# A change to a kernel

A Trainium2 kernel in Tile. Each change is traced through the code before it is run; then its result is given, and at the end why.

## The inputs

From the reference program:

~~~python
D_MODEL = 1024
BATCH = 1
SEQ = 1024
DEPTH = 2
DEC_BATCH = 8
DEC_SEQ = 4
PAST_LEN = 1024
PAGE_SIZE = 128
H_A = 4
DK_A = 32
DV_A = 64
RET_CHUNK = 128
RET_THETA = 10000.0
H_B = 8
KV_B = 2
G_B = H_B // KV_B
HD_B = 64
WINDOW = 128
ROPE_THETA = 500000.0
ROT_B = HD_B // 4
W_C = 256
POOL_WINDOWS = (2, 4, 8, 16)
N_POOL = 4
GC = W_C // N_POOL
POOL_HIST = 15
H_D = 4
DK_D = 64
DV_D = 64
HGRN_CHUNK = 16
W_A = H_A * DV_A
W_B = H_B * HD_B
W_D = H_D * DV_D
N_BRANCH = 4
BRANCH_WIDTHS = (W_A, W_B, W_C, W_D)
W_MIX = W_A + W_B + W_C + W_D
IN_WIDTHS = (
    H_A * DK_A, H_A * DK_A, W_A, W_A,
    H_B * HD_B, KV_B * HD_B, KV_B * HD_B, W_B,
    W_C, W_C,
    H_D * DK_D, H_D * DK_D, W_D, W_D,
    N_BRANCH * D_MODEL,
)
D_IN = sum(IN_WIDTHS)
EPS = 1e-6
kernel_name = "hybrid_gated_parallel_decoder_step"
_drawn_inputs = setup_inputs
def setup_inputs(seed: int = 0) -> dict:
    key = jax.random.key(seed)
    ks = jax.random.split(key, 17)
    def nrm(k, shape, s):
        return jax.random.normal(k, shape, jnp.float32) * s
    return {
        "x_prompt": nrm(ks[0], (BATCH, SEQ, D_MODEL), 1.0),
        "x_sample": nrm(ks[1], (DEC_BATCH, DEC_SEQ, D_MODEL), 1.0),
        "state_ret": nrm(ks[2], (DEPTH, DEC_BATCH, H_A, DK_A, DV_A), 0.5),
        "cache_swa_k": nrm(ks[3], (DEPTH, DEC_BATCH, WINDOW, KV_B, HD_B), 1.0),
        "cache_swa_v": nrm(ks[4], (DEPTH, DEC_BATCH, WINDOW, KV_B, HD_B), 1.0),
        "state_pool": nrm(ks[5], (DEPTH, DEC_BATCH, POOL_HIST, W_C), 1.0),
        "state_hgrn": nrm(ks[6], (DEPTH, DEC_BATCH, H_D, DK_D, DV_D), 0.5),
        "w_in": nrm(ks[7], (DEPTH, D_MODEL, D_IN), D_MODEL ** -0.5),
        "w_branch": nrm(ks[8], (DEPTH, W_MIX, D_MODEL), (W_MIX // N_BRANCH) ** -0.5),
        "w_out": nrm(ks[9], (DEPTH, D_MODEL, D_MODEL), D_MODEL ** -0.5),
        "g_pre": 1.0 + nrm(ks[10], (DEPTH, D_MODEL), 0.1),
        "g_post": 1.0 + nrm(ks[11], (DEPTH, D_MODEL), 0.1),
        "attn_sink": nrm(ks[12], (DEPTH, H_B), 0.5),
        "w_pool": nrm(ks[13], (DEPTH, N_POOL, GC, GC), GC ** -0.5),
        "pool_scale": 1.0 + nrm(ks[14], (DEPTH, W_C), 0.1),
        "g_hgrn": 1.0 + nrm(ks[15], (DEPTH, W_D), 0.1),
        "lower_bounds": nrm(ks[16], (DEPTH, H_D * DK_D), 0.1),
    }
def setup_inputs(seed=0):
    import zlib
    import numpy as np
    out = dict(_drawn_inputs(seed))
    spreads = {}
    factors = {'attn_sink': 8.0}
    for name, (base, spread) in spreads.items():
        noise = np.random.default_rng([zlib.crc32(name.encode()), seed]).standard_normal(out[name].shape)
        drawn = base * np.exp(spread * noise) if base else spread * noise
        out[name] = __import__('jax').numpy.asarray(drawn.astype(out[name].dtype))
    for name, factor in factors.items():
        out[name] = (out[name] * factor).astype(out[name].dtype)
    return out
~~~

## The kernel

This version passes the check below. Parts that the changes do not touch are left out, as marked.

~~~python
import math
from contextlib import ExitStack
import numpy as np
import concourse.bass as bass
import concourse.tile as tile
from concourse import mybir
F32 = mybir.dt.float32
F32R = mybir.dt.float32r
U8 = mybir.dt.uint8
AF = mybir.ActivationFunctionType
ALU = mybir.AluOpType
AX = mybir.AxisListType
DEPTH = 2
DM = 1024
SEQ = 1024
NB = 8
NS = 4
T = SEQ + NB * NS
KT = DM // 128
CH = [(0, 400), (400, 400), (800, 256)]
EPS = 1e-6
NEG = -1e30
RD, RA, RB = 1.4, 0.8, 1.0
T_QD, T_FD, T_ID, T_UC, T_ZC, T_QA, T_KA, T_VA, T_ZD, T_QB, T_KB, T_VB, T_ZA, T_ZB, T_G = (
    0, 2, 4, 6, 8, 10, 11, 12, 14, 16, 20, 21, 22, 24, 28)
BR_NK = {"A": 2, "B": 4, "C": 2, "D": 2}
BR_OFF = {"A": 0, "B": 2, "C": 6, "D": 8}
BR_IDX = {"A": 0, "B": 1, "C": 2, "D": 3}
def build(tc, nc, I, O):
    ctx = ExitStack()
    with ctx, tc.manual_schedule(engines={mybir.EngineType.PE}):
        _build(ctx, tc, nc, I, O)
def _build(ctx, tc, nc, I, O):
    cp = ctx.enter_context(tc.tile_pool(name="cp", bufs=1))
    vp = ctx.enter_context(tc.tile_pool(name="vp", bufs=17))
    np_ = ctx.enter_context(tc.tile_pool(name="np", bufs=5))
    wp = ctx.enter_context(tc.tile_pool(name="wp", bufs=11))
    hp = ctx.enter_context(tc.tile_pool(name="hp", bufs=10))
    wt = ctx.enter_context(tc.tile_pool(name="wt", bufs=2))
    sm = ctx.enter_context(tc.tile_pool(name="sm", bufs=14))
    pp = ctx.enter_context(tc.tile_pool(name="pp", bufs=3, space=bass.MemoryType.PSUM))
    pm = ctx.enter_context(tc.tile_pool(name="pm", bufs=5, space=bass.MemoryType.PSUM))
    dr = ctx.enter_context(tc.tile_pool(name="dr", bufs=1, space=bass.MemoryType.DRAM))
    def V(dt=F32, name="v"):
        return vp.tile([128, 2, T], dt, tag="v", name=name)
    def N(n=400, dt=F32, name="n"):
        return np_.tile([128, n], dt, tag="n", name=name)
    def W(shape=(128, 512), dt=F32, name="w"):
        return wp.tile(list(shape), dt, tag="w", name=name)
    def H(shape=(128, 256), dt=F32, name="h"):
        return hp.tile(list(shape), dt, tag="h", name=name)
    def S(n, name="s"):
        return sm.tile([128, n], F32, tag="s", name=name)
    def PP(shape, name="ps"):
        return pp.tile(list(shape), F32, tag="p", name=name)
    def PM(shape, name="pq"):
        return pm.tile(list(shape), F32, tag="m", name=name)
    mm = nc.tensor.matmul
    vec = nc.vector
    act = nc.scalar
    gp = nc.gpsimd
    dma = nc.sync.dma_start
    ident = cp.tile([128, 128], F32, name="ident")
    blk1 = cp.tile([128, 128], F32R, name="blk1")
    blk1f = blk1.bitcast(F32)
    one = cp.tile([128, 128], F32, name="one")
    eps = cp.tile([128, 1], F32, name="eps")
    lvm = cp.tile([128, 4, 64], U8, name="lvm")
    dma(ident, I["ident"])
    lvf = W((128, 256), F32, "lvf")
    dma(lvf, I["lvm"].rearrange("p a b -> p (a b)"))
    vec.tensor_copy(lvm.rearrange("p a b -> p (a b)"), lvf)
    b0 = W((128, 128), F32, "b0")
    dma(b0, I["blk"])
    vec.memset(eps, EPS)
    vec.memset(one, 1.0)
    vec.tensor_copy(blk1, b0)
    lbt = cp.tile([128, 2, DEPTH], F32, name="lbt")
    lb = cp.tile([128, DEPTH, 2], F32, name="lb")
    omlb = cp.tile([128, DEPTH, 2], F32, name="omlb")
    dma(lbt, I["lower"])
    for p in range(2):
        mx = S(1, "lbm")
        vec.tensor_reduce(mx, lbt[:, p, :], axis=AX.X, op=ALU.max, negate=True)
        ex = S(DEPTH, "lbe")
        act.activation(ex, lbt[:, p, :], AF.Exp, bias=mx)
        su = S(1, "lbs")
        vec.tensor_reduce(su, ex, axis=AX.X, op=ALU.add)
        vec.reciprocal(su, su)
        vec.tensor_scalar(ex, ex, su, None, op0=ALU.mult)
        for l in range(1, DEPTH):
            vec.tensor_add(ex[:, l:l + 1], ex[:, l:l + 1], ex[:, l - 1:l])
        for l in range(DEPTH):
            vec.tensor_sub(lb[:, l, p:p + 1], ex[:, l:l + 1], ex[:, 0:1])
    vec.tensor_scalar(omlb, lb, -1.0, 1.0, op0=ALU.mult, op1=ALU.add)
    gpre = cp.tile([128, DEPTH, KT], F32, name="gpre")
    gpost = cp.tile([128, DEPTH, KT], F32, name="gpost")
    psc = cp.tile([128, DEPTH, 2], F32, name="psc")
    ghg = cp.tile([128, DEPTH, 2], F32, name="ghg")
    sink = cp.tile([128, DEPTH, 8], F32, name="sink")
    sinks = cp.tile([128, DEPTH, 2], F32, name="sinks")
    for t_, n_ in ((gpre, "gpre"), (gpost, "gpost"), (psc, "psc"), (ghg, "ghg"), (sink, "sink"), (sinks, "sinks")):
        dma(t_, I[n_])
    bm = cp.tile([32, 8], F32, name="bm")
    dma(bm, I["bm"])
    xmid = dr.tile([128, KT, T], F32, name="xmid")
    oA = dr.tile([128, DEPTH, 2, T], F32, name="oA")
    weights = {}
    wseq, wpos, wnext = [], {}, [0]
    def plan_w(key, src, n):
        wpos[key] = len(wseq)
        wseq.append((key, src, n))
    def load_w(key, src, n):
        if n <= 512:
            raw, hi, lo = W((128, n), F32, "br"), W((128, n), F32R, "bh"), W((128, n), F32R, "bl")
        else:
            raw = wt.tile([128, n], F32, tag="r", name="wr", bufs=1)
            hi = wt.tile([128, n], F32R, tag="h", name="wh", bufs=2)
            lo = wt.tile([128, n], F32R, tag="l", name="wl", bufs=2)
        dma(raw, src)
        act.copy(hi, raw)
        vec.tensor_sub(lo, raw, hi.bitcast(F32))
        weights[key] = (hi.rearrange("p (k m) -> p k m", m=128), lo.rearrange("p (k m) -> p k m", m=128))
    def prefetch(n):
        while wnext[0] < min(n, len(wseq)):
            load_w(*wseq[wnext[0]])
            wnext[0] += 1
    def get_w(key):
        prefetch(wpos[key] + 1)
        return weights.pop(key)
    def mm3(ps, w, n, hi, lo, nk):
        whi, wlo = w
        for k in range(nk):
            mm(ps, whi[:, k, :], hi(k), start=(k == 0), stop=False)
            mm(ps, whi[:, k, :], lo(k), start=False, stop=False)
            mm(ps, wlo[:, k, :], hi(k), start=False, stop=(k == nk - 1))
    def split(dhi, dlo, src):
        act.copy(dhi, src)
        vec.tensor_sub(dlo, src, dhi.bitcast(F32))
    def rms_rstd(ssum, n):
        ps = PM((128, n), "msps")
        mm(ps, one, ssum, start=True, stop=True)
        act.activation(ssum, ps, AF.Sqrt, bias=eps, scale=1.0 / DM)
        vec.reciprocal(ssum, ssum)
    def norm_stats(n, xk):
        ssum = N(n, F32, "ssum")
        for k in range(KT):
            if k == 0:
                act.activation(ssum, xk(k), AF.Square)
            else:
                sq = N(n, F32, "sq")
                act.activation(sq, xk(k), AF.Square)
                vec.tensor_add(ssum, ssum, sq)
            if k % 2:
                yield
        rms_rstd(ssum, n)
        return ssum
    def norm_apply(l, c, xk, rs, hT):
        c0, n = CH[c]
        for k in range(KT):
            xs = xk(k)
            (gp if k % 2 else vec).tensor_mul(xs, xs, rs)
            hi = hT[0][k // 2][:, k % 2, c0:c0 + n]
            lo = hT[1][k // 2][:, k % 2, c0:c0 + n]
            g = gpre[:, l, k:k + 1]
            act.activation(hi, xs, AF.Copy, scale=g)
            vec.scalar_tensor_tensor(lo, xs, g, hi.bitcast(F32), op0=ALU.mult, op1=ALU.subtract)
            if k % 2:
                yield
    def new_hT():
        return ([V(F32R, "hhi") for _ in range(4)], [V(F32R, "hlo") for _ in range(4)])
    def kview(tiles, c0, n):
        return lambda k: tiles[k // 2][:, k % 2, c0:c0 + n]
    class Layer:
        pass
    def w_in_src(l, t):
        return I["w_in"][l, t]
    def w_br_src(l, i, m):
        o, k = BR_OFF[i], BR_NK[i]
        return I["w_br"][l, m][:, o * 128:(o + k) * 128]
    def swap_rope(raw, dst, tab, mask, n):
        sh = N(n, F32, "ropesh")
        vec.stream_shuffle(sh, raw, mask)
        gp.tensor_mul(sh, sh, tab[:, 1, :])
        vec.tensor_mul(dst, raw, tab[:, 0, :])
        vec.tensor_add(dst, dst, sh)
    MASK_A = [(i + 16) % 32 for i in range(32)]
    MASK_B = [8 + i for i in range(8)] + [i for i in range(8)] + list(range(16, 32))
    def head_norm(src, g):
        prev = None
        items = [(p, c0, n) for p in range(2) for c0, n in CH]
        for it in items + [None]:
            if prev is not None:
                (p, c0, n), sq = prev
                v = src[:, p, c0:c0 + n]
                ps = PM((128, n), "hn")
                mm(ps, blk1f, sq, start=True, stop=True)
                act.activation(sq, ps, AF.Sqrt, bias=eps, scale=1.0 / 64)
                vec.reciprocal(sq, sq)
                if g is None:
                    vec.tensor_mul(v, v, sq)
                else:
                    vec.scalar_tensor_tensor(v, v, g[p], sq, op0=ALU.mult, op1=ALU.mult)
            if it is not None:
                p, c0, n = it
                sq = W((128, n), F32, "hsq")
                act.activation(sq, src[:, p, c0:c0 + n], AF.Square)
                prev = (it, sq)
            yield
    def mix_D(l, Q, F, VT):
        SBD = H((128, 2, 128), F32, "SBD")
        sc = [H((128, 2, 128), F32, f"scD{i}") for i in range(2)]
        gp.memset(SBD, 0.0)
        for t in sc:
            gp.memset(t, 0.0)
        LV = (4, 8, 16, 32)
        def delta_prep(Qj, Fj, K, nb):
# ... lines 218 to 227 left out
            for p in range(2):
# ... lines 229 to 234 left out
                prl = W((128, nb * 10), F32R, "prl")
                split(prh, prl, pr.rearrange("p n s -> p (n s)"))
                prs.append((prh, prl))
            return prs
        def delta_mm(prs, nb):
            out = []
            for prh, prl in prs:
                ps = PM((128, nb, 10), "dps")
                psf = ps.rearrange("p n s -> p (n s)")
                mm(psf, blk1, prh, start=True, stop=False)
                mm(psf, blk1, prl, start=False, stop=True)
                out.append(ps)
            return out
        def delta_out(pss, Vj, nb):
            v4 = Vj.rearrange("p a (n f) -> p a n f", f=4)
            tmps = []
            for p, ps in enumerate(pss):
                tmp = W((128, nb, 10), F32, "dtmp")
                o = 0
# ... lines 254 to 261 left out
        def double(P, Sx, h, n):
            Pv = P.rearrange("p a (n f) -> p (a n) f", f=2 * h)
            Sv = Sx.rearrange("p a (n f) -> p (a n) f", f=2 * h)
            nb = 2 * n // (2 * h)
            vec.tensor_mul(Sv[:, :, 0:h], Sv[:, :, 0:h], Pv[:, :, 2 * h - 1:2 * h].to_broadcast([128, nb, h]))
            vec.tensor_mul(Pv[:, :, h:2 * h], Pv[:, :, h:2 * h], Pv[:, :, h - 1:h].to_broadcast([128, nb, h]))
        class Chunk:
            pass
        def views(s0, n):
            return Q[:, :, s0:s0 + n], F[:, :, s0:s0 + n], VT[:, :, s0:s0 + n]
        def prep1(j):
            c = Chunk()
            c.j = j
            c.Q, c.F, c.V = views(128 * j, 128)
            c.K = H((128, 2, 128), F32, "Kd")
            c.P = H((128, 2, 128), F32, "Pd")
            c.S = H((128, 2, 128), F32, "Sd")
            vec.tensor_scalar(c.K, c.F, -1.0, 1.0, op0=ALU.mult, op1=ALU.add)
            gp.tensor_copy(c.P, c.F)
            gp.memset(c.S, 1.0)
            c.pr = delta_prep(c.Q, c.F, c.K, 32)
            return c
# ... lines 284 to 302 left out
        def scores(c):
# ... lines 304 to 310 left out
            Y = [PM((128, 2, 64), f"Y{i}") for i in range(2)]
# ... lines 312 to 330 left out
            act.copy(c.kdn, tp[:, 1])
        def outs(c):
            j = c.j
            ops = PM((128, 2, 128), "opsD")
# ... lines 335 to 376 left out
        K = H((128, 2, 32), F32, "Kd")
        P = H((128, 2, 32), F32, "Pd")
# ... lines 379 to 424 left out
    def mix_C(l, U, CX):
        inv = H((128, 2, 16), F32, "invc")
        iw = H((128, 2), F32, "invw")
        dma(inv, I["invc"])
        dma(iw, I["invw"])
        wb = H((128, 2, 128), F32, "wpool")
        gp.memset(wb, 0.0)
        for t in range(2):
            for g in range(2):
                dma(wb[64 * g:64 * g + 64, t, 64 * g:64 * g + 64], I["w_pool"][l, 2 * t + g])
        dma(O["pool_p"][l], U[:, :, SEQ - 15:SEQ])
        ext = H((128, 2, 8, 16), F32, "ext_h")
        dma(ext[:, :, :, 1:16], I["st_pool"][l])
        yield
        for t in range(2):
            X, Y = CX[:, 0, :], CX[:, 1, :]
            u = U[:, t, :]
            ex = H((128, 8, 20), F32, "ext")
            vec.memset(ex[:, :, 0:1], 0.0)
            vec.tensor_copy(ex[:, :, 1:16], ext[:, t, :, 1:16])
            vec.tensor_copy(ex[:, :, 16:20], u[:, SEQ:T].rearrange("p (b t) -> p b t", t=4))
            dma(O["pool_s"][l, :, t], ex[:, :, 5:20])
            xs, ys = H((128, 8, 20), F32, "xs"), H((128, 8, 20), F32, "ys")
            def dbl(dst, src, sh, sl):
                vec.tensor_add(dst[sl, sh:SEQ], src[sl, sh:SEQ], src[sl, 0:SEQ - sh])
                vec.tensor_copy(dst[sl, 0:sh], src[sl, 0:sh])
            def dbs(dst, src, sh, lo, sl):
                vec.tensor_add(dst[sl, :, lo:20], src[sl, :, lo:20], src[sl, :, lo - sh:20 - sh])
            a, lo_, hi_ = slice(0, 128), slice(0, 64), slice(64, 128)
            dbl(X, u, 1, a)
            dbs(xs, ex, 1, 1, a)
            if t == 0:
                dbl(Y, X, 2, hi_)
                dbs(ys, xs, 2, 3, hi_)
            else:
                dbl(Y, X, 2, a)
                dbs(ys, xs, 2, 3, a)
                yield
                dbl(X, Y, 4, a)
                dbs(xs, ys, 4, 7, a)
                dbl(Y, X, 8, hi_)
                dbs(ys, xs, 8, 15, hi_)
            yield
            for sl, src, srs in ((lo_, X, xs), (hi_, Y, ys)):
                i16 = W((128, 16), F32, "i16")
                vec.tensor_mul(i16[sl], src[sl, 0:16], inv[sl, t, :])
                vec.tensor_sub(X[sl, 0:16], i16[sl], u[sl, 0:16])
                vec.scalar_tensor_tensor(X[sl, 16:SEQ], src[sl, 16:SEQ], iw[sl, t:t + 1], u[sl, 16:SEQ],
                                         op0=ALU.mult, op1=ALU.subtract)
                vec.scalar_tensor_tensor(X[sl, SEQ:T].rearrange("p (b t) -> p b t", t=4), srs[sl, :, 16:20],
                                         iw[sl, t:t + 1], ex[sl, :, 16:20], op0=ALU.mult, op1=ALU.subtract)
            yield
            for c0, n in CH:
                ps = PM((128, n), "psC")
                mm(ps, wb[:, t, :], X[:, c0:c0 + n], start=True, stop=True)
                act.activation(u[:, c0:c0 + n], ps, AF.Copy, scale=psc[:, l, t:t + 1])
            yield
    def mix_A(l, QK, VT):
# ... lines 483 to 488 left out
        SBD = H((128, 256), F32, "SBDA")
# ... lines 490 to 494 left out
        def prep(j):
            c = Chunk()
            c.j, s0 = j, 128 * j
            c.V, c.q, c.k = VT[:, :, s0:s0 + 128], QK[:, 0, s0:s0 + 128], QK[:, 1, s0:s0 + 128]
            for h in range(4):
                sl = slice(32 * h, 32 * h + 32)
                gp.tensor_copy(qb[sl, h, :], c.q[sl])
            c.qd = H((128, 128), F32, "qdA")
            gp.tensor_mul(c.qd, c.q, qk[:, 0, :])
            return c
        def scores(c):
# ... lines 506 to 516 left out
            vec.tensor_mul(c.kdn, tps[:, 2, :], qk[:, 1, :])
        def outs(c):
            j = c.j
            kvp = PM((128, 256), "kvA")
# ... lines 521 to 610 left out
        mx = S(ng, "mx")
        o = 0
        for ps, s in zip(ps_list, S_list):
# ... lines 614 to 618 left out
        vec.tensor_tensor(mx, mx, sk, op=ALU.max)
# ... lines 620 to 636 left out
    def mix_B(l, QB, KV):
# ... lines 638 to 670 left out
        def scores(u):
            u.S, pss = [], []
            for pr in range(2):
                ps = PM((128, 2, u.nk), "spsB")
                for g in range(2):
                    mm(ps[:, g, :], u.Q[pr][:, g, :], u.K[0], start=True, stop=False)
                    mm(ps[:, g, :], u.Q[pr][:, g, :], u.K[1], start=False, stop=True)
                pss.append(ps)
                u.S.append(W((128, 2, u.nk), F32, "SB"))
            softmax(pss, u.S, msk[:, 256 - u.nk:256], sink[:, l, 4 * u.kv:4 * u.kv + 4], 128, u.nk)
        def trans(u):
            u.PT = []
            for hf in range(u.nk // 128):
                tp = PM((128, 4, 128), "ptp")
                for g in range(4):
                    nc.tensor.transpose(tp[:, g, :], u.S[g // 2][:, g % 2, hf * 128:hf * 128 + 128], ident)
                PT = W((128, 512), F32, "PT")
                if hf:
                    act.copy(PT, tp.rearrange("p g q -> p (g q)"))
                else:
                    vec.tensor_copy(PT, tp.rearrange("p g q -> p (g q)"))
                u.PT.append(PT)
        def outs(us):
            u = us[0]
            s0 = 128 * u.j
            ops = PM((128, 4, 128), "opsB")
            for hf in range(u.nk // 128):
                for kv in range(2):
                    sl = slice(64 * kv, 64 * kv + 64)
                    mm(ops[sl].rearrange("p g q -> p (g q)"),
                       KV[:, 1, u.k0 + hf * 128:u.k0 + hf * 128 + 128][:, sl], us[kv].PT[hf],
                       start=(hf == 0), stop=(hf == u.nk // 128 - 1))
            act.copy(QB[0][:, :, s0:s0 + 128], ops[:, 0:2, :])
            vec.tensor_copy(QB[1][:, :, s0:s0 + 128], ops[:, 2:4, :])
        us = []
        for t in range(16 + 4):
            if t >= 5 and t % 2:
                outs(us[t - 5:t - 3])
            if 3 <= t < 19:
                trans(us[t - 3])
# ... lines 711 to 723 left out
        tp = PM((32, 128), "vsp")
        nc.tensor.transpose(tp, vts[:, 1, :], ident)
        vns = H((32, 128), F32, "vns")
        act.copy(vns, tp)
# ... lines 728 to 737 left out
        for kv in range(2):
            sl = slice(64 * kv, 64 * kv + 64)
            ps = PM((128, 2, 132), "spsBs")
            for b in range(NB):
                r = 32 * (b % 4)
                mm(ps[r:r + 32, b // 4, :], qs[sl, b // 2].rearrange("p g t -> p (g t)"), Ks[sl, b, :],
                   start=True, stop=True)
            Sx = W((128, 2, 132), F32, "SBs")
            sk = sinks[:, l, kv:kv + 1].to_broadcast([128, 2])
            softmax([ps], [Sx], mks, sk, 128, 132)
            pn = H((128, 2, 8, 4), F32, "pn")
# ... lines 749 to 754 left out
        for Sx, pn in Ss:
            tc_ = PM((128, 2, 128), "ptcs")
            tn = PM((32, 2, 128), "ptns")
            for hf in range(2):
                nc.tensor.transpose(tc_[:, hf, :], Sx[:, hf, 0:128], ident)
                nc.tensor.transpose(tn[:, hf, :], pn[:, hf].rearrange("p b t -> p (b t)"), ident)
            PTc = H((128, 2, 128), F32, "PTc")
            PTn = H((32, 2, 128), F32, "PTn")
# ... lines 763 to 767 left out
        for kv in range(2):
            sl = slice(64 * kv, 64 * kv + 64)
            PTc, PTn = PTs[kv]
            for hf in range(2):
                mm(osp[sl, hf, :], vns[:, sl], PTn[:, hf, :], start=True, stop=False)
                for r in range(4):
                    b = 4 * hf + r
                    mm(osp[sl, hf, 32 * r:32 * r + 32], Vs[:, b, sl], PTc[:, hf, 32 * r:32 * r + 32],
                       start=False, stop=(r == 3))
        ov = osp.rearrange("p f (a r g c t) -> p (f a) r g c t", a=2, r=2, g=4, c=2)
        for r2 in range(2):
            for g in range(4):
                dst = QB[g // 2][:, g % 2, SEQ:T].rearrange("p (x r t) -> p x r t", r=2, t=4)
                vec.tensor_copy(dst[:, :, r2, :], ov[:, :, r2, g, r2, :])
        yield
    side = []
    phase = [0.0]
    def step():
        while side:
            try:
                next(side[0])
                return
            except StopIteration:
                side.pop(0)
    def pump(rate=1.0):
        phase[0] += rate
        while phase[0] >= 1.0:
            step()
            phase[0] -= 1.0
    def drain(g=None):
        while side and (g is None or g in side):
            step()
    def unit(L, w, consume, c):
        c0, n = CH[c]
        ps = PP((128, n), "pj")
        mm3(ps, w, n, kview(L.hT[0], c0, n), kview(L.hT[1], c0, n), KT)
        consume(ps, c0, n)
    def proj(L, l, t, consume, rate=1):
        w = get_w(("in", l, t))
        prefetch(wpos["in", l, t] + 2)
        for c in range(3):
            unit(L, w, consume, c)
            pump(rate)
    def proj_first(L, l, ts, consumes, gens, rate):
        ws = [get_w(("in", l, t)) for t in ts]
        side.extend(gens)
        for c in range(3):
            drain(gens[c])
            for w, f in zip(ws, consumes):
                unit(L, w, f, c)
                pump(rate)
        prefetch(wpos["in", l, ts[-1]] + 2)
    def z_phase(L, l, i, tbase, o_of, Y, rate):
        nk = BR_NK[i]
        for t in range(nk):
            def cons(ps, c0, n, t=t):
                sg = N(n, F32, "zsg")
                act.activation(sg, ps, AF.Sigmoid)
                vec.tensor_mul(sg, ps, sg)
                gp.tensor_mul(sg, sg, o_of(t, c0, n))
                split(Y[0][t // 2][:, t % 2, c0:c0 + n], Y[1][t // 2][:, t % 2, c0:c0 + n], sg)
            proj(L, l, tbase + t, cons, rate)
    def gates(L, l, i, Y, first, last, rate):
        nk = BR_NK[i]
        for m in range(KT):
            if first and m % 2 == 0:
                L.acc.append(V(F32, "acc"))
            acc = L.acc[m // 2][:, m % 2, :]
            t = T_G + 8 * BR_IDX[i] + m
            w = get_w(("in", l, t))
            prefetch(wpos["in", l, t] + 2)
            if nk == 2:
                w, wb = [x[:, 0:KT] for x in w], [x[:, KT:KT + 2] for x in w]
            else:
                wb = get_w(("br", l, i, m))
                prefetch(wpos["br", l, i, m] + 3)
            for c0, n in CH:
                ps = PP((128, n), "gt")
                mm3(ps, w, n, kview(L.hT[0], c0, n), kview(L.hT[1], c0, n), KT)
                sg = N(n, F32, "gsg")
                act.activation(sg, ps, AF.Sigmoid)
                pb = PM((128, n), "gb")
                mm3(pb, wb, n, kview(Y[0], c0, n), kview(Y[1], c0, n), nk)
                a = acc[:, c0:c0 + n]
                if first:
                    vec.tensor_mul(a, pb, sg)
                else:
                    vec.tensor_mul(sg, pb, sg)
                    if last:
                        vec.tensor_add(a, a, sg)
                    else:
                        gp.tensor_add(a, a, sg)
                pump(rate)
    def newY(nk):
        h = max(1, nk // 2)
        return ([V(F32R, "yhi") for _ in range(h)], [V(F32R, "ylo") for _ in range(h)])
    def plan(l):
        tiles = lambda t, n: [plan_w(("in", l, t + i), w_in_src(l, t + i), 1024) for i in range(n)]
        def g(i):
            for m in range(KT):
                t = T_G + 8 * BR_IDX[i] + m
                if BR_NK[i] == 2:
                    plan_w(("in", l, t), I["w_g" + i][l, m], 1280)
                else:
                    tiles(t, 1)
                    plan_w(("br", l, i, m), I["w_brB"][l, m], 512)
        tiles(T_UC, 2)
        tiles(T_QD, 6)
        tiles(T_ZC, 2)
        g("C")
        tiles(T_QA, 4)
        tiles(T_ZD, 2)
        g("D")
        tiles(T_QB, 6)
        tiles(T_ZA, 2)
        g("A")
        tiles(T_ZB, 4)
        g("B")
    def post(l, c, outs, ssum, stats):
        last = l == DEPTH - 1
        c0, n = CH[c]
        xsrc = I["x"] if l == 0 else xmid
        yield
        rms_rstd(ssum, n)
        yield
        s2 = None if last else N(n, F32, "ssum")
        add = vec if c == 2 else gp
        for m in range(KT):
            xt = N(n, F32, "xt")
            dma(xt, xsrc[:, m, c0:c0 + n])
            vec.scalar_tensor_tensor(outs[m], outs[m], gpost[:, l, m:m + 1], ssum, op0=ALU.mult, op1=ALU.mult)
            add.tensor_add(outs[m], outs[m], xt)
            dma((O["y"] if last else xmid)[:, m, c0:c0 + n], outs[m])
            if not last:
                if m == 0:
                    act.activation(s2, outs[m], AF.Square)
                else:
                    act.activation(xt, outs[m], AF.Square)
                    add.tensor_add(s2, s2, xt)
            if m % 2:
                yield
        if not last:
            yield
            rms_rstd(s2, n)
            stats[c] = s2
    def layer(l, hT, gens):
        L = Layer()
        L.hT = hT
        L.acc = []
        def c_qd(t):
            def f(ps, c0, n):
                sg = N(n, F32, "qsg")
                act.activation(sg, ps, AF.Sigmoid)
                vec.tensor_mul(Q[:, t, c0:c0 + n], ps, sg)
            return f
        def c_fd(t):
            def f(ps, c0, n):
                sg = N(n, F32, "fsg")
                act.activation(sg, ps, AF.Sigmoid)
                vec.tensor_scalar(F[:, t, c0:c0 + n], sg, omlb[:, l, t:t + 1], lb[:, l, t:t + 1],
                                  op0=ALU.mult, op1=ALU.add)
            return f
        def c_copy(dst):
            def f(ps, c0, n):
                act.copy(dst[:, c0:c0 + n], ps)
            return f
        def c_rope(dst, tab, mask, scale=None):
            def f(ps, c0, n):
                raw = N(n, F32, "roperaw")
                act.activation(raw, ps, AF.Copy, scale=1.0 if scale is None else scale)
                swap_rope(raw, dst[:, c0:c0 + n], tab[:, :, c0:c0 + n], mask, n)
            return f
        def load_oA(t, c0, n):
            o = N(n, F32, "oAl")
            dma(o, oA[:, l, t, c0:c0 + n])
            return o
        U, CX = V(F32, "U"), V(F32, "CX")
        proj_first(L, l, [T_UC, T_UC + 1], [c_copy(U[:, t, :]) for t in range(2)], gens, 4)
        gC = mix_C(l, U, CX)
        side.append(gC)
        Q, F, VD = V(F32, "Q"), V(F32, "F"), V(F32, "VD")
        for t in range(2):
            proj(L, l, T_QD + t, c_qd(t))
        for t in range(2):
            proj(L, l, T_FD + t, c_fd(t))
        for t in range(2):
            proj(L, l, T_ID + t, c_copy(VD[:, t, :]))
        drain()
        side.append(mix_D(l, Q, F, VD))
        Y = newY(2)
        z_phase(L, l, "C", T_ZC, lambda t, c0, n: U[:, t, c0:c0 + n], Y, RD)
        gates(L, l, "C", Y, True, False, RD)
        drain()
        tabA = V(F32, "tabA")
        dma(tabA, I["ropeA"])
        QK, VA = V(F32, "QK"), V(F32, "VA")
        proj(L, l, T_QA, c_rope(QK[:, 0, :], tabA, MASK_A))
        proj(L, l, T_KA, c_rope(QK[:, 1, :], tabA, MASK_A))
        for t in range(2):
            proj(L, l, T_VA + t, c_copy(VA[:, t, :]))
        side.append(mix_A(l, QK, VA))
        Y = newY(2)
        z_phase(L, l, "D", T_ZD, lambda t, c0, n: VD[:, t, c0:c0 + n], Y, RA)
        gates(L, l, "D", Y, False, False, RA)
        drain()
        tabB = V(F32, "tabB")
        dma(tabB, I["ropeB"])
        QB, KV = [V(F32, "QB0"), V(F32, "QB1")], V(F32, "KV")
        for g in range(4):
            proj(L, l, T_QB + g, c_rope(QB[g // 2][:, g % 2, :], tabB, MASK_B, scale=0.125))
        proj(L, l, T_KB, c_rope(KV[:, 0, :], tabB, MASK_B))
        proj(L, l, T_VB, c_copy(KV[:, 1, :]))
        side.append(mix_B(l, QB, KV))
        Y = newY(2)
        z_phase(L, l, "A", T_ZA, load_oA, Y, RB)
        gates(L, l, "A", Y, False, False, RB)
        drain()
        Y = newY(4)
        z_phase(L, l, "B", T_ZB, lambda t, c0, n: QB[t // 2][:, t % 2, c0:c0 + n], Y, 1)
        gates(L, l, "B", Y, False, True, 1)
        mT = ([V(F32R, "mhi") for _ in range(4)], [V(F32R, "mlo") for _ in range(4)])
        def conv(c):
            c0, n = CH[c]
            for m in range(KT):
                split(mT[0][m // 2][:, m % 2, c0:c0 + n], mT[1][m // 2][:, m % 2, c0:c0 + n],
                      L.acc[m // 2][:, m % 2, c0:c0 + n])
                yield
        last = l == DEPTH - 1
        side.append(conv(0))
        drain()
        wo = []
        def load_out(m):
            if m % 2 == 0:
                wo.append((V(F32R, "wohi"), V(F32R, "wolo")))
            hi, lo = (x.rearrange("p a b -> p (a b)")[:, 1024 * (m % 2):1024 * (m % 2) + 1024] for x in wo[-1])
            for h in range(2):
                sl = slice(512 * h, 512 * h + 512)
                raw = W((128, 512), F32, "wor")
                dma(raw, I["w_out"][l, m][:, sl])
                act.copy(hi[:, sl], raw)
                vec.tensor_sub(lo[:, sl], raw, hi[:, sl].bitcast(F32))
        def wo_view(m):
            return [x.rearrange("p a b -> p (a b)")[:, 1024 * (m % 2):1024 * (m % 2) + 1024].rearrange(
                "p (k m) -> p k m", m=128) for x in wo[m // 2]]
        ov = V(F32, "outv")[:, :, :].rearrange("p a b -> p (a b)")
        allouts, stats = [], {}
        load_out(0)
        for c, (c0, n) in enumerate(CH):
            drain()
            if c < 2:
                side.append(conv(c + 1))
            if c:
                side.append(post(l, c - 1, outs, ssum, stats))
            ssum = N(n, F32, "ossum")
            outs = []
            for m in range(KT):
                if c == 0 and m + 1 < KT:
                    load_out(m + 1)
                ps = PP((128, n), "ot")
                mm3(ps, wo_view(m), n, kview(mT[0], c0, n), kview(mT[1], c0, n), KT)
                if c == 0 and m < 5:
                    om = ov[:, m * n:(m + 1) * n]
                elif c < 2:
                    om = W((128, n), F32, "om")
                else:
                    om = H((128, n), F32, "om")
                act.copy(om, ps)
                if m == 0:
                    act.activation(ssum, ps, AF.Square)
                else:
                    sq = N(n, F32, "osq")
                    act.activation(sq, ps, AF.Square)
                    (vec if c == 2 else gp).tensor_add(ssum, ssum, sq)
                outs.append(om)
                pump(2)
            allouts.append(outs)
        drain()
        if last:
            side.append(post(l, 2, outs, ssum, stats))
            return None, None
        nh = new_hT()
        def app(c):
            if c == 2:
                yield from post(l, 2, outs, ssum, stats)
            yield from norm_apply(l + 1, c, lambda k: allouts[c][k], stats[c], nh)
        return nh, [app(c) for c in range(3)]
    for l in range(DEPTH):
        plan(l)
    hT = new_hT()
    xv = [V(F32, "xv") for _ in range(4)]
    for c, (c0, n) in enumerate(CH):
        for k in range(4):
            dma(xv[k][:, :, c0:c0 + n], I["x"][:, 2 * k:2 * k + 2, c0:c0 + n])
    def start(c):
        c0, n = CH[c]
        xk = lambda k: xv[k // 2][:, k % 2, c0:c0 + n]
        rs = yield from norm_stats(n, xk)
        yield from norm_apply(0, c, xk, rs, hT)
    gens = [start(c) for c in range(3)]
    for l in range(DEPTH):
        hT, gens = layer(l, hT, gens)
    drain()
def _constants():
    f = np.float32
    C = {}
    C["ident"] = np.eye(128, dtype=f)
    blk = np.kron(np.eye(2), np.ones((64, 64)))
    C["blk"] = blk.astype(f)
    pos = np.concatenate([np.arange(SEQ), np.tile(SEQ + np.arange(NS), NB)]).astype(f)
    def rope_tab(theta, half, d_of):
        inv = np.power(f(theta), -np.arange(half, dtype=f) / f(half)).astype(f)
        tab = np.zeros((128, 2, T), f)
        for p in range(128):
            d = d_of(p)
            if d < 2 * half:
                ang = (pos * inv[d % half]).astype(f).astype(np.float64)
                tab[p, 0] = np.cos(ang)
                tab[p, 1] = np.sin(ang) * (-1.0 if d < half else 1.0)
            else:
                tab[p, 0] = 1.0
        return tab
    C["ropeA"] = rope_tab(10000.0, 16, lambda p: p % 32)
    C["ropeB"] = rope_tab(500000.0, 8, lambda p: p % 64)
    lg = np.log1p(-np.power(2.0, -5.0 - np.arange(4))).astype(np.float64)
    sc = 32.0 ** -0.5
    i = np.arange(128)
    rel = i[None, :] - i[:, None]
    C["dmA"] = np.stack([np.where(rel >= 0, np.exp(np.maximum(rel, 0) * g) * sc, 0.0) for g in lg], 1).astype(f)
    hd = np.repeat(np.arange(4), 32)
    qdec = np.exp((i[None, :] + 1.0) * lg[hd][:, None])
    kdec = np.exp((127.0 - i[:, None]) * lg[hd][None, :]) * sc
    C["qkdec"] = np.stack([qdec, kdec], 1).astype(f)
    C["cdA"] = np.stack([np.exp(128 * lg[hd]), np.exp(4 * lg[hd])], 1).astype(f)
    n = np.arange(32)
    b, t = n // 4, n % 4
    r4 = t[None, :] - t[:, None]
    ok = (b[None, :] == b[:, None]) & (r4 >= 0)
    C["dmAs"] = np.stack([np.where(ok, np.exp(np.maximum(r4, 0) * g) * sc, 0.0) for g in lg], 1).astype(f)
    C["kdAs"] = (np.exp((3.0 - t[:, None]) * lg[hd][None, :]) * sc).astype(f)
    C["qdAs"] = np.exp((t[None, :] + 1.0) * lg[hd][:, None]).astype(f)
    C["bm"] = (b[:, None] == np.arange(8)[None, :]).astype(f)
    q, l = i[:, None], i[None, :]
    C["swam"] = np.concatenate([np.where(l >= q, 0.0, NEG), np.where(l <= q, 0.0, NEG)], 1).astype(f)
    tt = (i % 8) % 4
    C["swas"] = np.concatenate([np.where(l >= tt[:, None], 0.0, NEG),
                                np.where(np.arange(4)[None, :] <= tt[:, None], 0.0, NEG)], 1).astype(f)
    r = i // 32
    C["bmB"] = (np.arange(8)[None, None, :] == (4 * np.arange(2)[None, :, None] + r[:, None, None])).astype(f)
    lv = np.zeros((128, 4, 64), f)
    for a, h in enumerate((4, 8, 16, 32)):
        blk_i = np.arange(64) // h
        lv[:, a] = (i[:, None] // (2 * h) == blk_i[None, :]) & (i[:, None] % (2 * h) < h)
    C["lvm"] = lv
    w = np.array([[2, 4], [8, 16]])
    wc = np.repeat(w, 64, axis=1).T
    C["invw"] = (1.0 / wc).astype(f)
    C["invc"] = (1.0 / np.minimum(np.arange(16)[None, None, :] + 1, wc[:, :, None])).astype(f)
    return C
# ... lines 1126 to 1140 left out
def prepare(inp):
    g = {k: np.asarray(v) for k, v in inp.items()}
    A = dict(_constants())
    cols, rows = _columns()
    x = np.concatenate([g["x_prompt"].reshape(SEQ, DM), g["x_sample"].reshape(NB * NS, DM)], 0)
    A["x"] = x.T.reshape(KT, 128, T).transpose(1, 0, 2)
    w = g["w_in"][:, :, cols].reshape(DEPTH, KT, 128, 60, 128)
    wi = w.transpose(0, 3, 2, 1, 4).reshape(DEPTH, 60, 128, 1024)
    w = g["w_branch"][:, rows, :].reshape(DEPTH, 10, 128, KT, 128)
    wb = w.transpose(0, 3, 2, 1, 4).reshape(DEPTH, KT, 128, 1280)
    A["w_in"] = wi
    for i, nk in BR_NK.items():
# ... lines 1153 to 1174 left out
OUTS = {
# ... lines 1176 to 1204 left out
def kernel(**inputs):
    import concourse.bacc as _bacc
    from concourse.bass_utils import run_bass_kernel_spmd as _run
    nc = _bacc.Bacc("TRN2", target_bir_lowering=False, num_devices=1)
    arrays = prepare(inputs)
    I = {k: nc.dram_tensor("in_" + k, v.shape, mybir.dt.from_np(v.dtype), kind="ExternalInput").ap()
         for k, v in arrays.items()}
    O = {k: nc.dram_tensor("out_" + k, s, F32, kind="ExternalOutput").ap() for k, s in OUTS.items()}
    with tile.TileContext(nc) as tc:
        build(tc, nc, I, O)
    r = _run(nc, [{"in_" + k: v for k, v in arrays.items()}], core_ids=[0])
    return finish({k: np.asarray(r.results[0]["out_" + k]) for k in OUTS})
~~~

## The check

Each version is built for the chip and then run in the instruction-level simulator with its race detector on. The run must end, and the outputs must be finite and agree with the reference within bounds. A version can fail by a data race, a semaphore race, a deadlock, NaN or inf, wrong values, a read of memory that it has not written, or a refusal by the build. The simulator fills memory that was never written with NaN and refuses most reads of bytes that still belong to an earlier tile. Tile gives a tile its slot at its first write; tiles of one tag take their slots in the order in which the code first writes them, while other ready work may be reordered; a deadlock over slots is found when the kernel is built. The race detector takes semaphore waits and drains, with what follows from them, as order. Queue order serves between TensorE's matmuls and transposes, except in the row-tile case below; on another engine it does not order a compute instruction's write after an earlier compute instruction's read, whatever the distance. It also counts as data races, when nothing orders them, two engines on one PSUM bank and 32-partition quadrant, reads included; two matmuls from different row tiles of one tiling mode into one bank and quadrant; and two Pool instructions in which different Q7 cores both read or both write the same 16 partitions, the cores being counted from each operand's start partition. A wait on an engine's compute instruction covers its earlier compute instructions. Most reads of SBUF or PSUM bytes last written under another tensor's name are refused, padding included.

## Change 1, to the kernel above

~~~diff
--- before.py
+++ after.py
@@ -20,7 +20,7 @@
 CH = [(0, 400), (400, 400), (800, 256)]
 EPS = 1e-6
 NEG = -1e30
-RD, RA, RB = 1.4, 0.8, 1.0
+RD, RA, RB = 1.0, 0.8, 0.8
 T_QD, T_FD, T_ID, T_UC, T_ZC, T_QA, T_KA, T_VA, T_ZD, T_QB, T_KB, T_VB, T_ZA, T_ZB, T_G = (
     0, 2, 4, 6, 8, 10, 11, 12, 14, 16, 20, 21, 22, 24, 28)
 BR_NK = {"A": 2, "B": 4, "C": 2, "D": 2}
@@ -66,43 +66,51 @@
     one = cp.tile([128, 128], F32, name="one")
     eps = cp.tile([128, 1], F32, name="eps")
     lvm = cp.tile([128, 4, 64], U8, name="lvm")
-    dma(ident, I["ident"])
-    lvf = W((128, 256), F32, "lvf")
-    dma(lvf, I["lvm"].rearrange("p a b -> p (a b)"))
-    vec.tensor_copy(lvm.rearrange("p a b -> p (a b)"), lvf)
-    b0 = W((128, 128), F32, "b0")
-    dma(b0, I["blk"])
     vec.memset(eps, EPS)
     vec.memset(one, 1.0)
-    vec.tensor_copy(blk1, b0)
+    xv = [V(F32, "xv") for _ in range(4)]
+    def load_x(c):
+        c0, n = CH[c]
+        for k in range(4):
+            dma(xv[k][:, :, c0:c0 + n], I["x"][:, 2 * k:2 * k + 2, c0:c0 + n])
+    load_x(2)
+    def load_consts():
+        dma(ident, I["ident"])
+        lvf = W((128, 256), F32, "lvf")
+        dma(lvf, I["lvm"].rearrange("p a b -> p (a b)"))
+        vec.tensor_copy(lvm.rearrange("p a b -> p (a b)"), lvf)
+        b0 = W((128, 128), F32, "b0")
+        dma(b0, I["blk"])
+        vec.tensor_copy(blk1, b0)
+        dma(lbt, I["lower"])
+        for p in range(2):
+            mx = S(1, "lbm")
+            vec.tensor_reduce(mx, lbt[:, p, :], axis=AX.X, op=ALU.max, negate=True)
+            ex = S(DEPTH, "lbe")
+            act.activation(ex, lbt[:, p, :], AF.Exp, bias=mx)
+            su = S(1, "lbs")
+            vec.tensor_reduce(su, ex, axis=AX.X, op=ALU.add)
+            vec.reciprocal(su, su)
+            vec.tensor_scalar(ex, ex, su, None, op0=ALU.mult)
+            for l in range(1, DEPTH):
+                vec.tensor_add(ex[:, l:l + 1], ex[:, l:l + 1], ex[:, l - 1:l])
+            for l in range(DEPTH):
+                vec.tensor_sub(lb[:, l, p:p + 1], ex[:, l:l + 1], ex[:, 0:1])
+        vec.tensor_scalar(omlb, lb, -1.0, 1.0, op0=ALU.mult, op1=ALU.add)
+        for t_, n_ in ((gpost, "gpost"), (psc, "psc"), (ghg, "ghg"), (sink, "sink"), (sinks, "sinks")):
+            dma(t_, I[n_])
+        dma(bm, I["bm"])
     lbt = cp.tile([128, 2, DEPTH], F32, name="lbt")
     lb = cp.tile([128, DEPTH, 2], F32, name="lb")
     omlb = cp.tile([128, DEPTH, 2], F32, name="omlb")
-    dma(lbt, I["lower"])
-    for p in range(2):
-        mx = S(1, "lbm")
-        vec.tensor_reduce(mx, lbt[:, p, :], axis=AX.X, op=ALU.max, negate=True)
-        ex = S(DEPTH, "lbe")
-        act.activation(ex, lbt[:, p, :], AF.Exp, bias=mx)
-        su = S(1, "lbs")
-        vec.tensor_reduce(su, ex, axis=AX.X, op=ALU.add)
-        vec.reciprocal(su, su)
-        vec.tensor_scalar(ex, ex, su, None, op0=ALU.mult)
-        for l in range(1, DEPTH):
-            vec.tensor_add(ex[:, l:l + 1], ex[:, l:l + 1], ex[:, l - 1:l])
-        for l in range(DEPTH):
-            vec.tensor_sub(lb[:, l, p:p + 1], ex[:, l:l + 1], ex[:, 0:1])
-    vec.tensor_scalar(omlb, lb, -1.0, 1.0, op0=ALU.mult, op1=ALU.add)
     gpre = cp.tile([128, DEPTH, KT], F32, name="gpre")
     gpost = cp.tile([128, DEPTH, KT], F32, name="gpost")
     psc = cp.tile([128, DEPTH, 2], F32, name="psc")
     ghg = cp.tile([128, DEPTH, 2], F32, name="ghg")
     sink = cp.tile([128, DEPTH, 8], F32, name="sink")
     sinks = cp.tile([128, DEPTH, 2], F32, name="sinks")
-    for t_, n_ in ((gpre, "gpre"), (gpost, "gpost"), (psc, "psc"), (ghg, "ghg"), (sink, "sink"), (sinks, "sinks")):
-        dma(t_, I[n_])
+    dma(gpre, I["gpre"])
     bm = cp.tile([32, 8], F32, name="bm")
-    dma(bm, I["bm"])
     xmid = dr.tile([128, KT, T], F32, name="xmid")
     oA = dr.tile([128, DEPTH, 2, T], F32, name="oA")
     weights = {}
@@ -142,19 +150,22 @@
         mm(ps, one, ssum, start=True, stop=True)
         act.activation(ssum, ps, AF.Sqrt, bias=eps, scale=1.0 / DM)
         vec.reciprocal(ssum, ssum)
-    def norm_stats(n, xk):
-        ssum = N(n, F32, "ssum")
+    def norm_stats(n, xk, on_pe):
+        ps = PM((128, n), "msps") if on_pe else None
+        ssum = W((128, n), F32, "ssum")
         for k in range(KT):
-            if k == 0:
-                act.activation(ssum, xk(k), AF.Square)
-            else:
-                sq = N(n, F32, "sq")
-                act.activation(sq, xk(k), AF.Square)
-                vec.tensor_add(ssum, ssum, sq)
-            if k % 2:
-                yield
-        rms_rstd(ssum, n)
-        return ssum
+            sq = W((128, n), F32, "sq") if k or on_pe else ssum
+            act.activation(sq, xk(k), AF.Square)
+            if on_pe:
+                mm(ps, one, sq, start=(k == 0), stop=(k == KT - 1))
+            elif k:
+                gp.tensor_add(ssum, ssum, sq)
+        yield ssum
+        if on_pe:
+            act.activation(ssum, ps, AF.Sqrt, bias=eps, scale=1.0 / DM)
+            vec.reciprocal(ssum, ssum)
+        else:
+            rms_rstd(ssum, n)
     def norm_apply(l, c, xk, rs, hT):
         c0, n = CH[c]
         for k in range(KT):
@@ -169,6 +180,15 @@
                 yield
     def new_hT():
         return ([V(F32R, "hhi") for _ in range(4)], [V(F32R, "hlo") for _ in range(4)])
+    def pack(n, count, dt, name):
+        per = 2 * T // n
+        out = []
+        while count - len(out) >= per or (count - len(out)) * n > 512:
+            t = V(dt, name).rearrange("p a b -> p (a b)")
+            out += [t[:, i * n:(i + 1) * n] for i in range(min(per, count - len(out)))]
+        while len(out) < count:
+            out.append(W((128, n), dt, name))
+        return out
     def kview(tiles, c0, n):
         return lambda k: tiles[k // 2][:, k % 2, c0:c0 + n]
     class Layer:
@@ -780,6 +800,9 @@
                 dst = QB[g // 2][:, g % 2, SEQ:T].rearrange("p (x r t) -> p x r t", r=2, t=4)
                 vec.tensor_copy(dst[:, :, r2, :], ov[:, :, r2, g, r2, :])
         yield
+    def list_gen(*gs):
+        for g in gs:
+            yield from g
     side = []
     phase = [0.0]
     def step():
@@ -808,14 +831,20 @@
         for c in range(3):
             unit(L, w, consume, c)
             pump(rate)
-    def proj_first(L, l, ts, consumes, gens, rate):
+    def run(g, n=None):
+        k = 0
+        for _ in g:
+            k += 1
+            if k == n:
+                return
+    def proj_first(L, l, ts, consumes, order, gens):
         ws = [get_w(("in", l, t)) for t in ts]
-        side.extend(gens)
-        for c in range(3):
-            drain(gens[c])
-            for w, f in zip(ws, consumes):
+        for c in order:
+            run(gens[c])
+            for i, (w, f) in enumerate(zip(ws, consumes)):
                 unit(L, w, f, c)
-                pump(rate)
+                for g in gens.get((c, i), ()):
+                    run(g, 1)
         prefetch(wpos["in", l, ts[-1]] + 2)
     def z_phase(L, l, i, tbase, o_of, Y, rate):
         nk = BR_NK[i]
@@ -883,34 +912,30 @@
         g("A")
         tiles(T_ZB, 4)
         g("B")
-    def post(l, c, outs, ssum, stats):
+    XADD = ((0, 1) * 4, (0, 1) * 4, (0, 1) * 4)
+    def post(l, c, outs, ssum, stats, xt):
         last = l == DEPTH - 1
         c0, n = CH[c]
-        xsrc = I["x"] if l == 0 else xmid
-        yield
         rms_rstd(ssum, n)
         yield
         s2 = None if last else N(n, F32, "ssum")
-        add = vec if c == 2 else gp
         for m in range(KT):
-            xt = N(n, F32, "xt")
-            dma(xt, xsrc[:, m, c0:c0 + n])
             vec.scalar_tensor_tensor(outs[m], outs[m], gpost[:, l, m:m + 1], ssum, op0=ALU.mult, op1=ALU.mult)
-            add.tensor_add(outs[m], outs[m], xt)
+            (vec if XADD[c][m] else gp).tensor_add(outs[m], outs[m], xt[m])
             dma((O["y"] if last else xmid)[:, m, c0:c0 + n], outs[m])
             if not last:
                 if m == 0:
                     act.activation(s2, outs[m], AF.Square)
                 else:
-                    act.activation(xt, outs[m], AF.Square)
-                    add.tensor_add(s2, s2, xt)
+                    sq = N(n, F32, "sq")
+                    act.activation(sq, outs[m], AF.Square)
+                    vec.tensor_add(s2, s2, sq)
             if m % 2:
                 yield
         if not last:
-            yield
             rms_rstd(s2, n)
             stats[c] = s2
-    def layer(l, hT, gens):
+    def layer(l, hT, order, gens):
         L = Layer()
         L.hT = hT
         L.acc = []
@@ -942,7 +967,7 @@
             dma(o, oA[:, l, t, c0:c0 + n])
             return o
         U, CX = V(F32, "U"), V(F32, "CX")
-        proj_first(L, l, [T_UC, T_UC + 1], [c_copy(U[:, t, :]) for t in range(2)], gens, 4)
+        proj_first(L, l, [T_UC, T_UC + 1], [c_copy(U[:, t, :]) for t in range(2)], order, gens)
         gC = mix_C(l, U, CX)
         side.append(gC)
         Q, F, VD = V(F32, "Q"), V(F32, "F"), V(F32, "VD")
@@ -985,16 +1010,16 @@
         Y = newY(4)
         z_phase(L, l, "B", T_ZB, lambda t, c0, n: QB[t // 2][:, t % 2, c0:c0 + n], Y, 1)
         gates(L, l, "B", Y, False, True, 1)
-        mT = ([V(F32R, "mhi") for _ in range(4)], [V(F32R, "mlo") for _ in range(4)])
+        mT = []
         def conv(c):
             c0, n = CH[c]
+            parts = pack(n, 2 * KT, F32R, "mT")
+            mT.append((parts[0::2], parts[1::2]))
             for m in range(KT):
-                split(mT[0][m // 2][:, m % 2, c0:c0 + n], mT[1][m // 2][:, m % 2, c0:c0 + n],
-                      L.acc[m // 2][:, m % 2, c0:c0 + n])
+                split(parts[2 * m], parts[2 * m + 1], L.acc[m // 2][:, m % 2, c0:c0 + n])
                 yield
         last = l == DEPTH - 1
-        side.append(conv(0))
-        drain()
+        run(conv(0))
         wo = []
         def load_out(m):
             if m % 2 == 0:
@@ -1009,24 +1034,28 @@
         def wo_view(m):
             return [x.rearrange("p a b -> p (a b)")[:, 1024 * (m % 2):1024 * (m % 2) + 1024].rearrange(
                 "p (k m) -> p k m", m=128) for x in wo[m // 2]]
-        ov = V(F32, "outv")[:, :, :].rearrange("p a b -> p (a b)")
-        allouts, stats = [], {}
+        stats, posts = {}, {}
+        allouts = []
+        nh = None if last else new_hT()
+        def app(c):
+            yield from norm_apply(l + 1, c, lambda k: allouts[c][k], stats[c], nh)
+        ov0 = V(F32, "outv").rearrange("p a b -> p (a b)")
         load_out(0)
+        conv12 = list_gen(conv(1), conv(2))
+        apps = {c: app(c) for c in range(3)}
+        xts = []
         for c, (c0, n) in enumerate(CH):
-            drain()
-            if c < 2:
-                side.append(conv(c + 1))
-            if c:
-                side.append(post(l, c - 1, outs, ssum, stats))
             ssum = N(n, F32, "ossum")
+            oms = ov0 if c == 0 else V(F32, "outv").rearrange("p a b -> p (a b)") if c == 1 else None
             outs = []
+            allouts.append(outs)
             for m in range(KT):
                 if c == 0 and m + 1 < KT:
                     load_out(m + 1)
                 ps = PP((128, n), "ot")
-                mm3(ps, wo_view(m), n, kview(mT[0], c0, n), kview(mT[1], c0, n), KT)
-                if c == 0 and m < 5:
-                    om = ov[:, m * n:(m + 1) * n]
+                mm3(ps, wo_view(m), n, mT[c][0].__getitem__, mT[c][1].__getitem__, KT)
+                if c < 2 and m < 5:
+                    om = oms[:, m * n:(m + 1) * n]
                 elif c < 2:
                     om = W((128, n), F32, "om")
                 else:
@@ -1037,35 +1066,50 @@
                 else:
                     sq = N(n, F32, "osq")
                     act.activation(sq, ps, AF.Square)
-                    (vec if c == 2 else gp).tensor_add(ssum, ssum, sq)
+                    vec.tensor_add(ssum, ssum, sq)
                 outs.append(om)
-                pump(2)
-            allouts.append(outs)
-        drain()
+                if c == 0:
+                    run(conv12, 4)
+                elif 0 < m < 6 or (m == 6 and c == 1):
+                    run(posts[c - 1], 1)
+                if c == 2 and m % 2 and not last:
+                    run(apps[0], 1)
+            xsrc = I["x"] if l == 0 else xmid[:, :, :]
+            xt = []
+            while len(xt) < KT:
+                k = len(xt)
+                g = min(2 * T // n, KT - k)
+                t = V(F32, "xt").rearrange("p a b -> p (a b)")[:, 0:g * n].rearrange("p (k n) -> p k n", n=n)
+                dma(t, xsrc[:, k:k + g, c0:c0 + n])
+                xt += [t[:, i, :] for i in range(g)]
+            posts[c] = post(l, c, outs, ssum, stats, xt)
         if last:
-            side.append(post(l, 2, outs, ssum, stats))
-            return None, None
-        nh = new_hT()
-        def app(c):
-            if c == 2:
-                yield from post(l, 2, outs, ssum, stats)
-            yield from norm_apply(l + 1, c, lambda k: allouts[c][k], stats[c], nh)
-        return nh, [app(c) for c in range(3)]
+            run(posts[1])
+            run(posts[2])
+            return None, None, None
+        gens = {0: apps[0], 1: apps[1], 2: apps[2],
+                (0, 0): [posts[1]], (0, 1): [posts[2]] * 5, (1, 1): [posts[2]] * 2}
+        return nh, (0, 1, 2), gens
     for l in range(DEPTH):
         plan(l)
     hT = new_hT()
-    xv = [V(F32, "xv") for _ in range(4)]
-    for c, (c0, n) in enumerate(CH):
-        for k in range(4):
-            dma(xv[k][:, :, c0:c0 + n], I["x"][:, 2 * k:2 * k + 2, c0:c0 + n])
-    def start(c):
-        c0, n = CH[c]
-        xk = lambda k: xv[k // 2][:, k % 2, c0:c0 + n]
-        rs = yield from norm_stats(n, xk)
-        yield from norm_apply(0, c, xk, rs, hT)
-    gens = [start(c) for c in range(3)]
+    prefetch(1)
+    load_x(0)
+    prefetch(2)
+    load_x(1)
+    load_consts()
+    order = (2, 0, 1)
+    xk = lambda c: (lambda k: xv[k // 2][:, k % 2, CH[c][0]:CH[c][0] + CH[c][1]])
+    st = {c: norm_stats(CH[c][1], xk(c), c != 1) for c in order}
+    rs = {2: next(st[2])}
+    run(st[2])
+    rs[0] = next(st[0])
+    run(st[0])
+    rs[1] = next(st[1])
+    gens = {c: norm_apply(0, c, xk(c), rs[c], hT) for c in order}
+    gens[0, 0] = [st[1]]
     for l in range(DEPTH):
-        hT, gens = layer(l, hT, gens)
+        hT, order, gens = layer(l, hT, order, gens)
     drain()
 def _constants():
     f = np.float32
~~~

### Trace

1. Hunks in order.
 - `RD, RA, RB` become 1.0, 0.8, 0.8.
 - Prologue: `xv` (4 V tiles) and `load_x(2)` come first. Constants other than `gpre`, `eps` and `one` move into `load_consts`.
 - `norm_stats`: tag w instead of n, with an optional sum on TensorE into a PM tile.
 - `pack`: cuts V tiles (plus a W remainder) into chunk views.
 - `list_gen`, `run`, and `proj_first` with an order and a gens dict.
 - `post`: takes `xt` views of V tiles and splits its adds by `XADD`.
 - `layer`: `mT` through `pack`, a second `outv`, `posts`, `apps`, `nh` created early.
 - Main: new load order and the first layer's gens.

2. Prologue. Is a constant read before it is written? `norm_stats` and `rms_rstd` read `one` and `eps`; both memsets stay at the top. `norm_apply` reads `gpre`, whose `dma(gpre, I["gpre"])` stays. `ident`, `blk1`, `psc` and `sink` are first read in the layer, after `load_consts()`. `lbt`, `lb`, `bm` are closure names bound before the call. `prefetch(1)` and `prefetch(2)` follow `plan(l)`, and wt has 2 hi and 2 lo buffers. All three chunks of x get loaded: 2, 0, 1.

3. `norm_stats`, chunk 2 (n=256, on TensorE): eight `sq` W tiles feed `mm(ps, one, sq, start=(k == 0), stop=(k == KT - 1))`. Both operands are fp32 and the output is one bank of 1024 bytes; for n=400, 1600 bytes. No other group opens in that tile. `ssum` is first written by the Sqrt after the yield, before `norm_apply` reads it. Chunk 1: at k=0 `sq` is `ssum` itself, then seven Pool adds, all in SBUF. `rs[1]` holds the raw sum until `gens[0, 0] = [st[1]]` resumes it: `run(g, 1)` continues past the yield into `rms_rstd` and ends. Order (2, 0, 1) puts `run(gens[1])` after that, so chunk 1 is scaled by the finished reciprocal. Three `ssum` tiles plus temporaries fit in the 11 W slots.

4. Can `run` close a suspended generator? The generators stay referenced in `st`, `posts`, `apps`, `conv12` and `gens`, so returning from the `for` leaves them suspended.

5. `pack`: per = 2112 // 400 = 5. For 16 parts: V (5), V (10), V (15), then 1 × 400 is not above 512, so one W. For n=256 per = 8: two V. The largest view ends at 2000 or 2048, inside 2112. Part 15 is a lo part, so `dhi.bitcast` never falls on the W tile. `mT[c][0]` and `mT[c][1]` take even and odd parts, hi and lo, as `split` writes them.

6. Is `mT[c]` complete in time? `run(conv(0))` exhausts chunk 0. `run(conv12, 4)` at m=0,1 does chunk 1 and at m=2,3 chunk 2. All are done before c=1.

7. V slots (17), in first-write order, once the gates end and `hT` and `Y` can go. acc 4 + mT0 3 = 7; first wo pair 9; outv0 10; at m=0 two tiles of mT1: 12. m=1: second wo pair 14, third mT1 tile 15. m=2: first mT2 tile 16. m=3: the third wo pair would make 18. Does it wait for ever? Splits 0-3 of conv(2), issued at m=2, are the last readers of acc[0] and acc[1], and they depend on no matmul that needs the third wo pair; so 14 + 2 = 16. Then the second mT2 tile gives 17, and the remaining acc tiles go: 15. m=5: fourth wo pair 17. At the end of c=0 the two xt tiles wait for mT0's last matmul, already issued with all its weights: 17 − 3 + 2 = 16; outv1 makes 17.

8. Chunk 1 onward: mT1 and xt0 go, xt1 (2) enters. At c=2: mT2 2, wo 8, outv 2, xt1 2 = 14. At m=1 `apps[0]` adds two `nh` tiles: 16. Pair wo[0] ends with the m=1 matmuls, so m=3 again reaches 16; m=5 with wo[1] gone and m=7 with wo[2] gone stay within that. The xt2 tile comes after those releases. The following layer begins with nh 8, outv1 and xt2; U, CX, Q, F, VD fit.

9. `post` has five yields. At c=1, m=1..6 is six runs, so `stats[0]` is set before `apps[0]` starts at c=2, m=1; its four yields match m=1,3,5,7. At c=2 `posts[1]` gets five runs and its sixth from `(0, 0)`. `posts[2]` gets five at (0, 1) and finishes at (1, 1). `app` evaluates `stats[c]` only when first resumed, at c=1 and c=2 respectively, so both keys exist. In the last layer both posts are exhausted by `run`.

10. N slots (5): at the worst, c=2, s2 of chunk 0, ssum1, ssum2, s2 of chunk 1 are live, 4, leaving one for `osq` or `sq`. Each such square is consumed by the `vec.tensor_add` written directly after it, before the next first write. Tight, yet it moves. W: mT remainders 2, om 3 + 3, raw tiles in passing: under 11. H: 8 om of 10; mix_B was drained, and mix_C starts after chunk 2 is applied.

11. xt views: `dma(t, xsrc[:, k:k+g, c0:c0 + n])` writes exactly the g·n elements read; for n=400 groups are 5 and 3. In layer 1 the source is `xmid`, whose chunk DMAs in layer 0's posts all precede it in the code; Tile tracks that DRAM tile. Every `outs[m]` is stored before `norm_apply` scales it in place, an access pair Tile orders. `XADD` gives Pool only SBUF operands, on all 128 partitions.

12. Rates: fewer steps of mix_D and mix_B may run inside the gates; the `drain()` after each finishes them before VD or QB is read. Parts of mix_D, mix_A and mix_B are left out, but their order of steps is unchanged. TensorE keeps code order, and for its data a later step waits only for earlier code.

13. PSUM: each new group has its own PM tile, and the Trainium skill's PSUM page says `first_mm` clears bits in the whole bank for the quadrants written; no two tiles share a bank here.

14. Forecast: no failing line appeared. The riskiest new access is the third wo pair at c=0, m=3 with V at 16, closed by `run(conv12, 4)` at m=2 freeing two acc tiles; next is the single spare N slot at c=2. A pass is expected.

Verdict before the run: it passes the check (chance of passing: 86 in 100).

### Result

The version passed the check.

## Why change 1 passed

A near version was refused by the build:

~~~text
ValueError: only gpsimd can initiate dmas that cast (dtypes that differ, or float32r to float32r), but attempted to cast in_=AP(tensor=DRamTensorHandle(name='in_x', shape=VecI64([128, 8, 1056]), dtype=dt.float32r, base_partition=0, manual_sbuf_range=None, manual_base_name=None, donated_from=None), offset=0, ap=[[8448, 128], [1056, 2], [1, 400]], const_val=None, runtime_checks=(), dep_tracking_offset=None) to out=AP(tensor=Tile(name='mhi_9780', shape=VecI64([128, 2, 1056]), dtype=dt.float32r, base_partition=0, manual_sbuf_range=None, manual_base_name=None, donated_from=None), offset=0, ap=[[2112, 128], [1056, 2], [1, 400]], const_val=None, runtime_checks=(), dep_tracking_offset=None)
[cut]
~~~

From that version to this one (the hunks that bear on the fault; 3 others are left out):

~~~diff
--- before.py
+++ after.py
@@ -1002,10 +1011,11 @@
         z_phase(L, l, "B", T_ZB, lambda t, c0, n: QB[t // 2][:, t % 2, c0:c0 + n], Y, 1)
         gates(L, l, "B", Y, False, True, 1)
-        mT = ([V(F32R, "mhi") for _ in range(4)], [V(F32R, "mlo") for _ in range(4)])
+        mT = []
         def conv(c):
             c0, n = CH[c]
+            parts = pack(n, 2 * KT, F32R, "mT")
+            mT.append((parts[0::2], parts[1::2]))
             for m in range(KT):
-                split(mT[0][m // 2][:, m % 2, c0:c0 + n], mT[1][m // 2][:, m % 2, c0:c0 + n],
-                      L.acc[m // 2][:, m % 2, c0:c0 + n])
+                split(parts[2 * m], parts[2 * m + 1], L.acc[m // 2][:, m % 2, c0:c0 + n])
                 yield
         last = l == DEPTH - 1
@@ -1036,17 +1046,15 @@
         xts = []
         for c, (c0, n) in enumerate(CH):
-            xts.append([mT[0][m // 2][:, m % 2, c0:c0 + n].bitcast(F32) for m in range(KT)])
-        for c, (c0, n) in enumerate(CH):
             ssum = N(n, F32, "ossum")
+            oms = ov0 if c == 0 else V(F32, "outv").rearrange("p a b -> p (a b)") if c == 1 else None
             outs = []
             allouts.append(outs)
-            posts[c] = post(l, c, outs, ssum, stats, xts[c])
             for m in range(KT):
                 if c == 0 and m + 1 < KT:
                     load_out(m + 1)
                 ps = PP((128, n), "ot")
-                mm3(ps, wo_view(m), n, kview(mT[0], c0, n), kview(mT[1], c0, n), KT)
-                if c == 0 and m < 5:
-                    om = ov[:, m * n:(m + 1) * n]
+                mm3(ps, wo_view(m), n, mT[c][0].__getitem__, mT[c][1].__getitem__, KT)
+                if c < 2 and m < 5:
+                    om = oms[:, m * n:(m + 1) * n]
                 elif c < 2:
                     om = W((128, n), F32, "om")
@@ -1068,6 +1076,12 @@
                     run(apps[0], 1)
             xsrc = I["x"] if l == 0 else xmid[:, :, :]
-            for k in range(4):
-                dma(mT[0][k][:, :, c0:c0 + n], xsrc[:, 2 * k:2 * k + 2, c0:c0 + n].bitcast(F32R))
+            xt = []
+            while len(xt) < KT:
+                k = len(xt)
+                g = min(2 * T // n, KT - k)
+                t = V(F32, "xt").rearrange("p a b -> p (a b)")[:, 0:g * n].rearrange("p (k n) -> p k n", n=n)
+                dma(t, xsrc[:, k:k + g, c0:c0 + n])
+                xt += [t[:, i, :] for i in range(g)]
+            posts[c] = post(l, c, outs, ssum, stats, xt)
         if last:
             run(posts[1])
~~~

The residual input is loaded by `nc.sync.dma_start`, and that is where the change could most easily have broken.

The near version reused the `mT` tiles as the landing place: `dma(mT[0][k][:, :, c0:c0 + n], xsrc[...].bitcast(F32R))`, with `mhi` declared `F32R`. Its message names exactly this pair, `in_x` as float32r into `mhi_9780`, with pattern `[1, 400]` at offset 0. That is the k=0 load of chunk 0. Bitcasting the source did not help: the message counts "float32r to float32r" as a cast and allows casts on gpsimd only. The Trainium skill's DMA page states the same rule: a float32r source is read as float32, so a float32r destination always casts, and a cast needs the GpSimd queue. The message and the page agree.

This version lands the data in `V(F32, "xt")` with `dma(t, xsrc[:, k:k + g, c0:c0 + n])`, float32 on both sides, so nothing casts. The kernel before the change was protected by `xt = N(n, F32, "xt")`. `mT` is still float32r, but only `split` writes it, through ScalarE and VectorE.

The extra `xt` and `outv` tiles cost V slots. The recount peaks at 17 of 17, with `conv(2)` freeing `acc` in time.

On a chip. No chip run of this version is shown, and a pass in the simulator leaves that open.

The trace in hindsight. Steps 7 and 8 decide the slot risk, and step 7's counts hold on a recount: 16 after the first chunk-2 `mT` tile, 14 once `acc[0]` and `acc[1]` go, 16 with the third wo pair, 17 with the second chunk-2 tile, 15 after the rest of `acc`, and 17 with the fourth pair. Step 9's five yields and six resumes hold as well.

Step 11 checked the size and the order of the `xt` DMA but not its dtypes on the sync queue, which is the near version's fault, so that risk was left unclosed. Step 12 rests partly on left-out lines of `mix_A`, `mix_B` and `mix_D`. The pass settles, for the build and the simulator, the doubt over the single spare N slot in step 10.

To carry over. When a change moves a DMA's destination into a reused tile, check both dtypes against the issuing queue: a float32r destination counts as a cast even from a source bitcast to float32r, and only gpsimd may issue it.
